# A change to a kernel

A Trainium2 kernel in raw Bass. Each change is traced through the code before it is run; then its result is given, and at the end why.

## The inputs

From the reference program:

~~~python
D_MODEL = 1024
BATCH = 1
SEQ = 1024
DEPTH = 2
CHUNK = 64
N_META = 16
Q_BLOCK = 128
A_HEADS = 4
A_DH = 64
A_DV = 2 * A_DH
A_QK = A_HEADS * 2 * A_DH
A_W = A_HEADS * A_DV
B_HEADS = 8
B_DH = 64
B_W = B_HEADS * B_DH
EVEN_W = A_W + B_W
EVEN_SPLITS = (A_QK, A_QK, A_W, A_W, B_W, B_W, B_W, B_W)
EVEN_IN = 2 * A_QK + 2 * A_W + 4 * B_W
C_HEADS = 8
C_NOPE = 128
C_ROPE = 64
C_DV = 128
C_QK = C_NOPE + C_ROPE
Q_LORA = 512
KV_LORA = 256
C_W = C_HEADS * C_DV
ODD_SPLITS = (Q_LORA, KV_LORA, C_ROPE, C_W)
ODD_IN = Q_LORA + KV_LORA + C_ROPE + C_W
ROPE_THETA = 10000.0
LN_EPS = 1e-5
RMS_EPS = 1e-6
ALPHA = (2.0 * DEPTH) ** 0.25
BETA = (8.0 * DEPTH) ** -0.25
N_EVEN = (DEPTH + 1) // 2
N_ODD = DEPTH // 2
kernel_name = "hybrid_diff_stickbreak_mla_streaming"
_drawn_inputs = setup_inputs
def setup_inputs(seed: int = 0) -> dict:
    key = jax.random.key(seed)
    k = jax.random.split(key, 18)
    n = jax.random.normal
    f32 = jnp.float32
    return {
        "x": n(k[0], (BATCH, SEQ, D_MODEL), f32),
        "meta": n(k[1], (N_META, D_MODEL), f32),
        "ln_g": 1.0 + 0.02 * n(k[2], (DEPTH, D_MODEL), f32),
        "ln_b": 0.02 * n(k[3], (DEPTH, D_MODEL), f32),
        "ev_w_in": n(k[4], (N_EVEN, D_MODEL, EVEN_IN), f32) * D_MODEL ** -0.5,
        "ev_w_out": n(k[5], (N_EVEN, EVEN_W, D_MODEL), f32) * (EVEN_W ** -0.5 * BETA),
        "ev_lam_q1": 0.1 * n(k[6], (N_EVEN, A_DH), f32),
        "ev_lam_k1": 0.1 * n(k[7], (N_EVEN, A_DH), f32),
        "ev_lam_q2": 0.1 * n(k[8], (N_EVEN, A_DH), f32),
        "ev_lam_k2": 0.1 * n(k[9], (N_EVEN, A_DH), f32),
        "ev_subln": 1.0 + 0.02 * n(k[10], (N_EVEN, A_DV), f32),
        "od_w_in": n(k[11], (N_ODD, D_MODEL, ODD_IN), f32) * D_MODEL ** -0.5,
        "od_q_norm": 1.0 + 0.02 * n(k[12], (N_ODD, Q_LORA), f32),
        "od_w_uq": n(k[13], (N_ODD, Q_LORA, C_HEADS * C_QK), f32) * Q_LORA ** -0.5,
        "od_kv_norm": 1.0 + 0.02 * n(k[14], (N_ODD, KV_LORA), f32),
        "od_w_ukv": n(k[15], (N_ODD, KV_LORA, C_HEADS * (C_NOPE + C_DV)), f32) * KV_LORA ** -0.5,
        "od_w_out": n(k[16], (N_ODD, C_W, D_MODEL), f32) * (C_W ** -0.5 * BETA),
    }
def setup_inputs(seed=0):
    import zlib
    import numpy as np
    out = dict(_drawn_inputs(seed))
    spreads = {}
    factors = {'meta': 4.227,
     'ev_lam_q1': 64.0,
     'ev_lam_k1': 6.28,
     'ev_lam_q2': 4.479,
     'ev_lam_k2': 8.0,
     'ev_subln': 8.0,
     'od_q_norm': 8.0,
     'od_w_uq': 2.98,
     'od_kv_norm': 8.0}
    for name, (base, spread) in spreads.items():
        noise = np.random.default_rng([zlib.crc32(name.encode()), seed]).standard_normal(out[name].shape)
        drawn = base * np.exp(spread * noise) if base else spread * noise
        out[name] = jnp.asarray(drawn.astype(out[name].dtype))
    for name, factor in factors.items():
        out[name] = (out[name] * factor).astype(out[name].dtype)
    return out
~~~

## The kernel

This version passes the check below. Parts that the changes do not touch are left out, as marked.

~~~python
import concourse.bass as bass
from concourse import mybir
from collections import namedtuple
from contextlib import ExitStack
import math
import numpy as np
F32 = mybir.dt.float32
F32R = mybir.dt.float32r
BF16 = mybir.dt.bfloat16
ALU = mybir.AluOpType
ACT = mybir.ActivationFunctionType
AX_X = mybir.AxisListType.X
META, SEQ, D = 16, 1024, 1024
TOK = META + SEQ
KD = D // 128
CHUNK = 64
# ... lines 17 to 19 left out
NB = SEQ // 128
A_UNITS, B_UNITS, HEADS = 4, 4, 8
UNITS = A_UNITS + B_UNITS
X_FIRST = {(k0, c0): n for n, (k0, _, c0, _) in enumerate(X_PIECES)}
DH = 64
SCALE64 = DH ** -0.5
SLOPES = [2.0 ** (-8.0 * (h + 1) / A_UNITS) for h in range(A_UNITS)]
# ... lines 27 to 32 left out
NRING = 3
SCORE_BANKS = ((2, 3, 4), (2, 3, 4))
TURN_BANKS = ((5, 6), (5, 6), (5, 6))
META_Q = NB
# ... lines 37 to 45 left out
    return list(CHUNKS)
def query_cols(i):
    return (0, META) if i == META_Q else (META + 128 * i, 128)
# ... lines 49 to 62 stand in the diff
LAT_NORMS = [(kind, c) for kind in ("ncq", "nckv") for c in range(len(CHUNKS))]
LAT_NORM_AT = {s: n for n, s in enumerate(LAT_NORMS)}
NO_HI = ("v0", "vn", "cq", "ckv")
KT_OF = {"q0": KD, "k0": KD, "v0": KD, "g0": KD, "cq": KD, "ckv": KD, "kpe": KD, "g1": KD,
         "kn": KVL_T, "vn": KVL_T, "qn": QL_T, "qr": QL_T}
def proj(kind, u):
    return [("P", kind, u, c) for c in range(len(CHUNKS))]
def between(a, b):
    return [step for pair in zip(a, b) for step in pair]
# ... lines 72 to 85 stand in the diff
P_OWNER = ["pool" if GROUPS[g][1] == "C" else "dve"
           for g, i, slot in TSTEPS]
FIRST_B = min(t for t in range(len(TSTEPS)) if GROUPS[TSTEPS[t][0]][1] == "B")
def kind_of(t):
    return GROUPS[TSTEPS[t][0]][1]
def unit_groups(layer, u):
    return [g for g in range(len(GROUPS)) if GROUPS[g][0] == layer and GROUPS[g][2] == u]
def chunk_of(i):
    q0, _ = query_cols(i)
    return next(c for c, (c0, w) in enumerate(CHUNKS) if q0 + 128 <= c0 + w)
# ... lines 96 to 151 left out
OUT_TILES = [[k for k in order if k < KD - 1] + [KD - 1] for order in WO_ORDER]
EARLY_WO = 4
FILLS = [O_STEPS[:2], O_STEPS[NB + 1:NB + 1 + 2]]
WO_OWNER = [["dve" if k in (1,2,) else "pool" for k in range(KD)], ["dve" if k % 3 == 1 else "pool" for k in range(KD)]]
TABLE_NS = 1283
NEAR = {"pe": 0, "act": 0, "dve": 0, "pool": 0, "sp": 0}
RANK = {"pe": "SXTVp", "act": "TSEYQPW", "dve": "PTSMCYFWO", "pool": "CDGQVWO", "sp": "FLO"}
class Lines:
    def __init__(self, banks, table):
        self.table = table
        self.lines, self.ended, self.turns, self.turned = {}, {}, [], {}
# ... lines 163 to 165 left out
    def put(self, engine, line, step, ns, after=(), tail=0, table=None):
        self.lines.setdefault((engine, line), []).append((step, ns, [k for k in after if k], tail, table))
    def load(self, table):
        return TABLE_NS if table not in (None, self.table) else 0
    def put_turned(self, step, *parts):
        self.turned[step] = parts
# ... lines 172 to 174 left out
        if any(key not in self.ended for key in after):
            return None
        return max([self.free[engine]] + [self.ended[key] + 60 * (key[0] != engine) for key in after])
    def run(self):
        while True:
            best = None
            for engine in RANK:
                heads = []
                for rank, line in enumerate(RANK[engine]):
                    steps = self.lines.get((engine, line))
                    at = self.begins(engine, line, steps[0][2]) if steps else None
# ... lines 186 to 188 left out
                if heads:
                    first = min(heads)[0] + NEAR[engine]
                    at, rank, line = min((h for h in heads if h[0] <= first), key=lambda h: h[1])
# ... lines 192 to 195 left out
            at, engine, line = best
            step, ns, _, tail, table = self.lines[engine, line].pop(0)
# ... lines 198 to 209 left out
def first_tiles(i):
    return (i + 2) // 2
def weave(layer):
    L = Lines(len(TURN_BANKS[layer]), "exp" if layer else None)
    units = range(HEADS if layer else UNITS)
    groups = [g for u in units for g in unit_groups(layer, u)]
# ... lines 216 to 220 left out
        c0, w = CHUNKS[c]
# ... lines 222 to 233 left out
    for n, s in enumerate(s_steps):
        _, t, m, c = s
        g, i, slot = TSTEPS[t]
        _, kind, u, head, _ = GROUPS[g]
        chunks = score_chunks(i)
        w = chunks[c][1]
        after = [freed(s_steps[n - len(banks)])] if n >= len(banks) else []
# ... lines 241 to 259 left out
        if c == len(chunks) - 1 and m == maps_of(kind) - 1:
# ... lines 261 to 263 left out
            elif kind == "C":
                L.put("dve", "C", ("C", t), 260, [("act", ("E", t, 0))], 90)
                cut = META + 128 * first_tiles(i) if slot else 0
                if slot:
                    L.put("pool", "C", ("C", t, 0), 0.84 * cut + 184, [("dve", ("C", t))], 70)
                L.put("pool", "C", ("C", t), 0.84 * (n_all - cut) + 184, [("dve", ("C", t))], 70)
            else:
                L.put("dve", "C", ("C", t), 2.45 * n_all + 50, [("act", s), emptied(g)], 90)
    ring, stored = [], []
    for g in groups:
# ... lines 274 to 296 stand in the diff
        over = ("dve", ("Y", g - 1)) if g > groups[0] else None
# ... lines 298 to 304 stand in the diff
                                            evacuated(("P", "g0", u, max(chunk_of(i) for i in blocks)))], 70)
                if u < UNITS - 1:
                    L.put("sp", "F", y, 65, [("pool", y)], 2500)
                    stored.append(y)
        elif kind == "C":
            L.put("dve", "Y", y, 330, [("pe", ring[-1]), ("sp", ("L", u)) if u else None], 90)
# ... lines 311 to 314 left out
        if kind == "A" and g == unit_groups(0, u)[-1]:
# ... lines 316 to 319 left out
        if kind == "C" and g == unit_groups(1, u)[-1] and u + 1 < HEADS:
# ... lines 321 to 324 left out
    def weight(n):
        kind, u = WEIGHTS[n]
# ... lines 327 to 329 left out
        stored = []
        if kind == "y":
            stored = [("sp", ("Y", unit_groups(layer, UNITS - 2)[-1]))]
# ... lines 333 to 341 left out
    for at, k in enumerate(WO_ORDER[layer]):
# ... lines 343 to 365 left out
    for s in within:
        _, kind, u, c = s
        c0, w = CHUNKS[c]
        before = [read(within[turn[s] - 2])] if turn[s] >= 2 else []
# ... lines 370 to 388 left out
        if kind not in NO_HI:
            wait = []
            if kind == "g0" and c == 0 and u >= 1:
                wait = [("dve", ("P", "rms0", u - 1, 2)) if u - 1 < A_UNITS else ("pool", ("Y", unit_groups(0, u - 1)[-1]))]
# ... lines 393 to 412 left out
        if kind in ("q0", "qr"):
            L.put("pool", "Q", s, 1400 if kind == "q0" else 900, [("dve", s)], 70)
        if kind in ("v0", "vn") and c == 2:
# ... lines 416 to 455 left out
    for layer in range(2):
# ... lines 457 to 522 left out
T_TURN, RING, _t, _r = {}, {}, 0, 0
# ... lines 524 to 526 left out
        T_TURN[_s] = _t
        _t += 1
    if _s[0] == "T":
        T_TURN[_s[1], _s[2]] = _t
# ... lines 531 to 537 left out
T_BANK, T_BEFORE, _had = [], [], {}
# ... lines 539 to 550 left out
STORES = [s for s in ORDER["sp"] if s[0] in ("F", "Y")]
STORE_AT = {s: n for n, s in enumerate(STORES)}
# ... lines 553 to 562 left out
def trunk_kernel(nc, ht, x, meta, w0, wo0, w1, wuq_n, wuq_r, wukv, wo1, lng, lnb, lam, subln,
# ... lines 564 to 568 left out
    with ctx:
        def sem(name):
            return ctx.enter_context(nc.semaphore(name))
        def sb(name, shape, dt, where=ctx):
            return where.enter_context(nc.sbuf_tensor(name, shape, dt))
# ... lines 574 to 578 left out
        eye = sb("eye", [128, 128], F32)
# ... lines 580 to 585 left out
        st = ExitStack()
        kst = sb("kst", [128, 2, 2, TOK], F32R, st)
        ot = sb("ot", [128, TOK], F32, st)
        vtok = sb("vtok", [128, 2, 2, 9, 128], F32R, st)
        qst = sb("qst", [128, 2, 2, TOK], F32R, st)
        vt = sb("vt", [128, TOK], F32, st)
        gate = sb("gate", [128, TOK], F32, st)
        sq = sb("sq", [128, TOK], F32, st)
# ... lines 594 to 600 stand in the diff
        st2 = ExitStack()
        xin = sb("xin", [128, KD, TOK], F32, st2)
        st2.close()
        ring = sb("ring", [128, NRING, 2, 512], F32R, st)
        tb = sb("tb", [128, 2, 2, TOK], F32, st)
        pb = sb("pb", [128, 2, 2, TOK], F32, st)
        st.close()
        st = ExitStack()
# ... lines 609 to 611 left out
        st.close()
        st = ExitStack()
        h1t = sb("h1t", [128, 2, KD, TOK], F32R, st)
# ... lines 615 to 621 stand in the diff
        st2 = ExitStack()
        lraw = sb("lraw", [128, QL_T + KVL_T, TOK], F32, st2)
        gtmp = sb("gtmp", [128, 2, TOK], F32, st2)
        st2.close()
        st.close()
        st = ExitStack()
# ... lines 628 to 637 left out
        kpe = sb("kpe", [128, TOK], F32R, st)
# ... lines 639 to 642 left out
        st = ExitStack()
# ... lines 644 to 649 left out
        bank = [ctx.enter_context(nc.psum_tensor(f"bank{n}", [128, 512], F32)) for n in range(8)]
        PO = bank[7]
        lat = {"ncq": (0, QL_T, 1), "nckv": (QL_T, KVL_T, 1 + QL_T)}
        L0T = dict(ring=ring, pb=pb, vtok=vtok, vt=vt, gate=gate, ot=ot)
        L1T = dict(ring=ring1, pb=pb1, vtok=vtok1, vt=vt1, gate=gate1, ot=ot1)
# ... lines 655 to 660 stand in the diff
        names = """consts const_pool x_in_0 x_in_1 x_in_2 x_in_3 x_in_4 x_in_5 x_in_6 x_in_7 x_hi x_split
            w_raw_0 w_raw_1 w_ready y_split wo_hi wo_split_pool wo_split_dve
            wo_in_0 wo_in_1 wo_in_2 wo_in_3 wo_in_4 wo_in_5 wo_in_6 wo_in_7 proj_done proj_hi proj_evac proj_read rotated rms_log rms_inverse q_copied lat_sq lat_add lat_sum lat_root lat_norm lat_split
            s_done s_free_dve s_free_act max_ready exp_done inverted v_cleared v_stepped y_gated p_ready_dve p_ready_pool
            tr_done tr_hi tr_lo pv_done o_tmp o_evac sq_done unit_done y_stored_0 y_stored_1
# ... lines 666 to 668 left out
        S = {n: sem(n) for n in names}
# ... lines 670 to 677 left out
        def slot(name, n):
            return S[f"{name}_{n % 2}"]
        def arrived(eng, name, n):
            eng.wait_ge(slot(name, n), 16 * (n // 2 + 1))
# ... lines 682 to 685 left out
        lo_hi = lambda ap: ap.bitcast(F32)
# ... lines 687 to 708 left out
        LAST0 = last_turn("g0", UNITS - 1)
        LAST1 = last_turn("qn", HEADS - 1)
        def last_store(layer):
# ... lines 712 to 718 stand in the diff
                while issued[0] <= min(upto, len(WEIGHTS) - 1):
                    n = issued[0]
# ... lines 721 to 732 left out
                    sp.dma_start(dst, src).then_inc(slot("w_raw", n), 16)
                    issued[0] += 1
            def out_weight(layer, k):
                if layer == 0 and k == 0:
                    sp.wait_ge(S["s_done"], S_CHUNK[GROUP_STEPS[unit_groups(0, UNITS - 2)[-1]][-1], 0, 2] + 1)
                if layer == 0 and k == 2:
                    g = unit_groups(0, UNITS - 2)[-1]
                    sp.wait_ge(S["pv_done"], RING[g, len(turns_of(GROUPS[g][4])) - 1] + 1)
# ... lines 741 to 759 left out
            for s in ORDER["sp"]:
# ... lines 761 to 764 left out
                if s[0] == "P":
                    if s == ("P", "cq", 0, 0):
                        sp.wait_ge(S["tr_lo"], T_TURN[("O", 0, NB - 1), 1] + 1)
                        all_arrived(sp, "h_stored", NB)
                        sp.dma_start(ropet[:, :, :], rope).then_inc(S["rope_in"], 16)
                    if s[1] == "g1" and s[3] == len(CHUNKS) - 1:
                        sp.wait_ge(S["proj_evac"], EVAC_AT[s])
                        sp.dma_start(gd[s[2], :, META:TOK], gtmp[:, s[2] % 2, META:TOK]).then_inc(slot("g_stored", s[2]), 16)
                if s in STORE_AT:
# ... lines 774 to 777 left out
                    else:
                        layer, kind, u, head, _ = GROUPS[s[1]]
# ... lines 780 to 785 left out
                    sp.dma_start(dst, src).then_inc(slot("y_stored", STORE_AT[s]), 16)
                if s[0] == "L":
                    if s[1] == 0:
                        all_arrived(sp, "g_stored", HEADS)
                    else:
                        sp.wait_ge(S["o_evac"], unit_groups(1, s[1] - 1)[-1] + 1)
                    sp.dma_start(gate1[:, META:TOK], gd[s[1], :, META:TOK]).then_inc(S["g_loaded"], 16)
# ... lines 793 to 820 left out
        def _(pool):
            step = [0]
# ... lines 823 to 874 left out
            def clear_meta_values(layer):
# ... lines 876 to 882 left out
                    ins = nc.gpsimd.tensor_scalar(bufs(layer)["vtok"][:, :, part, 0, :],
                                                  eye[:, :].unsqueeze(1).to_broadcast([128, 2, 128]), 0.0, 0.0,
                                                  ALU.mult, ALU.mult)
# ... lines 886 to 888 left out
                if layer:
                    pool.wait_ge(S["v_cleared"], 2)
                    one_row = eye[DH:128, DH:DH + NB].unsqueeze(2).to_broadcast([128 - DH, NB, CHUNK])
                    for h in range(2):
                        to = qpe[DH:128, h, 1, META:TOK].rearrange("p (b two c) -> p b two c", two=2, c=CHUNK)
# ... lines 894 to 910 left out
            def copy_queries(s):
# ... lines 912 to 916 left out
                for m in range(2):
                    if kind == "q0":
                        to, from_ = qst[64:128, m, :, cc], qst[0:64, m, :, cc]
                    elif m == 0:
                        to, from_ = qpe[64:128, m, 0, cc], qpe[0:64, m, 0, cc]
                    else:
                        to, from_ = qpe[0:64, m, 0, cc], qpe[64:128, m, 0, cc]
# ... lines 924 to 928 left out
            def hide_keys():
                settled()
                all_arrived(pool, "h_stored", NB)
                one_row = eye[DH:128, DH:DH + NB].unsqueeze(2).to_broadcast([128 - DH, NB, CHUNK])
                to = kpe2[DH:128, META:TOK].rearrange("p (b two c) -> p b two c", two=2, c=CHUNK)
                nc.gpsimd.tensor_scalar(kpe2[DH:128, 0:META], eye[DH:128, 0:META], 0.0, 1.0, ALU.mult, ALU.mult)
                for half in range(2):
                    ins = nc.gpsimd.tensor_scalar(to[:, :, half, :], one_row, MASKED * half, 1.0, ALU.mult, ALU.mult)
                ins.then_inc(S["hide_rows"], 1)
                pool.wait_ge(S["hide_rows"], 1)
            def step_values(u):
# ... lines 940 to 942 left out
                pool.wait_ge(S["tr_done"], T_TURN["VT", 0, u - 1, 2] + 1)
                if u > A_UNITS + 1:
                    pool.wait_ge(S["o_evac"], unit_groups(0, u - 2)[-1] + 1)
# ... lines 946 to 954 left out
                pool.wait_ge(S["v_stepped"], u - A_UNITS + 1)
            def gate_group(g):
                _, _, u, _, blocks = GROUPS[g]
# ... lines 958 to 966 left out
            cleared = [0]
            weighted = [0]
# ... lines 969 to 978 stand in the diff
                        clear_meta_values(1)
                if s[0] == "P" and s[1] in ("q0", "qr"):
                    copy_queries(s)
                if s[0] == "LM" and s[3] == LAT_TILES[s[1]] - 2:
                    (t0, nt, _), (c0, w) = lat[s[1]], CHUNKS[s[2]]
                    tiles, cc = slice(t0, t0 + nt), slice(c0, c0 + w)
                    pool.wait_ge(S["lat_norm"], LAT_NORM_AT[s[1:3]] + 1)
                    split(big[:, 0, tiles, cc], big[:, 1, tiles, cc], lraw[:, tiles, cc]).then_inc(S["lat_split"], 1)
# ... lines 987 to 1006 left out
                if s[0] == "O":
                    layer, b = s[1], s[2]
                    n = O_AT[s]
                    from_ = split_[0]
# ... lines 1011 to 1014 left out
        def p_ready(eng, t, less=0):
            eng.wait_ge(S["p_ready_" + P_OWNER[t]], P_COUNT[t] - less)
        def p_free(eng, g):
            if g >= 2:
                eng.wait_ge(S["tr_done"], LAST_T[g - 2] + 1)
# ... lines 1020 to 1042 stand in the diff
            def split_x():
                for n, (k0, kn, c0, w) in enumerate(X_PIECES):
                    if n == len(X_PIECES) - 2:
# ... lines 1046 to 1048 left out
                    A(big[:, 0, ks, c0:c0 + w], xin[:, ks, c0:c0 + w], ACT.Copy).then_inc(S["x_hi"], 1)
            def square(kind, c, j):
                t0, nt, _ = lat[kind]
                c0, w = CHUNKS[c]
                if c == 0 and j == 0:
                    act.wait_ge(S["proj_evac"], last_evac(*(("cq", QL_T - 1) if kind == "ncq" else ("ckv", KVL_T - 1))))
                    act.wait_ge(S["proj_evac"], last_evac("kpe", 0))
# ... lines 1056 to 1064 left out
            def root(kind, c):
                src = lat_bank(kind, c)[:, 0:CHUNKS[c][1]]
                act.wait_ge(S["lat_sum"], LAT_NORM_AT[kind, c] + 1)
                A(src, src, ACT.Sqrt, bias=eps[:, 0:1], scale=1.0 / (128 * lat[kind][1])).then_inc(S["lat_root"], 1)
            def evacuate(s):
# ... lines 1070 to 1083 left out
                elif kind == "g0":
                    if c == 0 and u >= 1:
                        if u - 1 < A_UNITS:
                            act.wait_ge(S["proj_evac"], last_evac("rms0", u - 1))
                        else:
                            act.wait_ge(S["y_gated"], GATED[unit_groups(0, u - 1)[-1]])
# ... lines 1090 to 1117 left out
            def inverse_root(u):
                act.wait_ge(S["rms_log"], len(CHUNKS) * (u + 1))
                A(sq[:, :], sq[:, :], ACT.Exp, scale=-0.5).then_inc(S["rms_inverse"], 1)
            def out_weight(layer, k):
# ... lines 1122 to 1124 left out
                A(wok[:, 0, k, :], raw_out(layer, k), ACT.Copy).then_inc(S["wo_hi"], 1)
            def turned_v(s):
                _, layer, u, k = s
                if k == 0 and u >= 2:
                    g = unit_groups(layer, u - 2)[-1]
                    act.wait_ge(S["pv_done"], RING[g, len(turns_of(GROUPS[g][4])) - 1] + 1)
                if k == 0 and u == 0:
                    act.wait_ge(S["v_cleared"], layer + 1)
# ... lines 1133 to 1144 stand in the diff
                b = S_CHUNK[t, 0, c]
                act.wait_ge(S["s_done"], b + 1)
                src = bank[S_BANK[b]][0:rows, 0:w]
                A(tb[0:rows, t // 2 % 2, t % 2, c0:c0 + w], src, ACT.Sigmoid, scale=-SCALE64).then_inc(S["s_free_act"], 1)
            def exps(t, m):
                g, i, slot = TSTEPS[t]
                layer, kind, u, head, _ = GROUPS[g]
# ... lines 1152 to 1158 stand in the diff
                        all_arrived(act, "g_stored", HEADS)
                    p_free(act, g)
                act.wait_ge(S["max_ready"], STATS_DONE[t, m])
                if kind == "A":
                    A(tb[0:rows, t % 2, m, 0:n], tb[0:rows, t % 2, m, 0:n], ACT.Exp, bias=st_(6 + m, 7 + m),
                      scale=SLOPES[u], accum_out=st_(8 + m, 9 + m)).then_inc(S["exp_done"], 1)
                    return
                for c, (c0, w) in enumerate(score_chunks(i)):
                    b = S_CHUNK[t, 0, c]
                    A(weights_of(1, slice(0, 128), g, slot, c0, c0 + w), bank[S_BANK[b]][:, 0:w], ACT.Exp, bias=st_(6, 7),
                      scale=SCALE192, accum_out=st_(8 + c, 9 + c)).then_inc(S["s_free_act"], 1)
# ... lines 1170 to 1185 stand in the diff
            def norm_block(s):
                _, layer, b = s
                n = O_AT[s]
                rows = META if b == META_Q else 128
# ... lines 1190 to 1193 left out
            def store_block(s):
# ... lines 1195 to 1204 left out
                act.dma_start(dst[128 * b:128 * b + 128, a:D], (res1 if layer else res)[:, n % 2, a:D])\
                    .then_inc(slot("h_stored", NB * layer + b), 16)
            def turned_h(s):
                b = s[2]
                c0, w = query_cols(b)
                for k in range(2):
                    t = T_TURN[s, k]
                    act.wait_ge(S["tr_done"], t + 1)
                    A(h1t[:, 0, 4 * k:4 * k + 4, c0:c0 + w],
                      bank[T_BANK[t]][:, :].rearrange("p (j c) -> p j c", j=4)[:, :, 0:w], ACT.Copy).then_inc(S["tr_hi"], 1)
# ... lines 1215 to 1218 left out
            for s in ORDER["act"]:
# ... lines 1220 to 1244 left out
                elif s[0] == "SQ":
                    act.wait_ge(S["o_evac"], unit_groups(0, s[1])[-1] + 1)
                    if s[1] >= 1:
                        act.wait_ge(S["unit_done"], s[1])
                    if s[1] == A_UNITS - 1:
                        act.wait_ge(S["tr_done"], T_TURN["VT", 0, A_UNITS, 2] + 1)
# ... lines 1251 to 1264 left out
        def _(dve):
            V = nc.vector
            step = [0]
            def then(ins):
                step[0] += 1
                ins.then_inc(S["dve_step"], 1)
                dve.wait_ge(S["dve_step"], step[0])
            def constants():
                dve.wait_ge(S["consts"], 16 * N_CONSTS)
                for j in range(2):
                    then(V.tensor_tensor_reduce(out=lamv[:, 2 * j, :], in0=lamv[:, 2 * j, :], in1=lamv[:, 2 * j + 1, :],
                                                scale=1.0, scalar=0.0, op0=ALU.mult, op1=ALU.add,
# ... lines 1277 to 1372 left out
            def normalise(kind, c, k):
                t0, nt, _ = lat[kind]
                c0, w = CHUNKS[c]
                dve.wait_ge(S["dve_step"], step[0])
# ... lines 1377 to 1382 left out
            def turned_v(s):
                dve.wait_ge(S["tr_hi"], T_TURN[s] + 1)
                for dst, hi, src in v_parts(s, 1):
                    ins = V.tensor_tensor(dst, src, lo_hi(hi), ALU.subtract)
                ins.then_inc(S["tr_lo"], 1)
            def scores(t, m, c):
                g, i, slot = TSTEPS[t]
# ... lines 1390 to 1396 stand in the diff
                b = S_CHUNK[t, m, c]
                if kind == "C" and c == 0 and t - 4 >= FIRST_C:
                    p_ready(dve, t - 4)
                dve.wait_ge(S["s_done"], b + 1)
                src = bank[S_BANK[b]][0:rows, 0:w]
# ... lines 1402 to 1408 left out
                else:
                    step[0] += 1
                    V.reduce_max(mx, src, AX_X).then_inc(S["dve_step"], 1)
            def maxima(t, m):
                g, i, slot = TSTEPS[t]
# ... lines 1414 to 1420 stand in the diff
                    dve.wait_ge(S["s_free_dve"], S_FREED[S_CHUNK[t, m, n - 1]])
                else:
                    dve.wait_ge(S["dve_step"], step[0])
                nm, mx = st_(6 + m, 7 + m), st_(3 * m, 3 * m + 1)
                factor = SLOPES[u] if kind == "A" else SCALE192
                if n > 1:
                    mx = st_(3 * m, 3 * m + n)
                    V.tensor_tensor_reduce(out=mx, in0=mx, in1=mx, scale=-0.5 * factor, scalar=3.0e38, op0=ALU.add,
                                           op1=ALU.min, accum_out=nm).then_inc(S["max_ready"], 1)
                else:
                    V.tensor_scalar(nm, mx, -factor, None, ALU.mult).then_inc(S["max_ready"], 1)
            def weights(t):
# ... lines 1433 to 1439 stand in the diff
                if kind != "C":
                    p_free(dve, g)
# ... lines 1442 to 1448 left out
                elif kind == "B":
# ... lines 1450 to 1453 left out
                    k0 = TOK - 128 if i == META_Q else TOK - n
# ... lines 1455 to 1461 left out
                    else:
                        V.reciprocal(st_(13, 14), st_(8, 9)).then_inc(S["inverted"], 1)
# ... lines 1464 to 1473 stand in the diff
                c0, w = group_cols(g)
                O = B["ot"]
                if kind == "A":
                    if u >= 1 and g == unit_groups(0, u)[0]:
                        arrived(dve, "y_stored", STORE_AT["F", u - 1])
                    dve.wait_ge(S["pv_done"], RING[g, len(turns_of(blocks)) - 1] + 1)
                    V.tensor_copy(O[:, c0:c0 + w], PO[:, 0:w]).then_inc(S["o_evac"], 1)
                    return
# ... lines 1482 to 1488 stand in the diff
                    rows = slice(DH * head, DH * head + DH)
                    dve.wait_ge(S["o_tmp"], B_GROUPS.index(g) + 1)
                    for i in blocks:
                        q0, rows_ = query_cols(i)
                        at = slice(q0 - c0, q0 - c0 + (META if i == META_Q else 128))
# ... lines 1494 to 1498 left out
                else:
                    dve.wait_ge(S["g_loaded"], 16 * (u + 1))
                    dve.wait_ge(S["pv_done"], RING[g, len(turns_of(blocks)) - 1] + 1)
                    V.tensor_tensor(O[:, c0:c0 + w], PO[:, 0:w], gate1[:, c0:c0 + w], ALU.mult).then_inc(S["o_evac"], 1)
# ... lines 1503 to 1511 left out
            def add_block(s):
# ... lines 1513 to 1522 left out
                if n - (NB + 1) * layer >= 2:
# ... lines 1524 to 1526 left out
                    if layer == 0:
                        dve.wait_ge(S["tr_done"], T_TURN[before, 1] + 1)
# ... lines 1529 to 1548 left out
            def norm_block(s):
# ... lines 1550 to 1561 left out
                cuts = (0, D // 2, D) if n == 2 * NB else (0, D)
# ... lines 1563 to 1566 left out
            def turned_h(s):
                b = s[2]
                c0, w = query_cols(b)
                for k in range(2):
                    t = T_TURN[s, k]
                    dve.wait_ge(S["tr_hi"], t + 1)
                    V.tensor_tensor(h1t[:, 1, 4 * k:4 * k + 4, c0:c0 + w],
                                    bank[T_BANK[t]][:, :].rearrange("p (j c) -> p j c", j=4)[:, :, 0:w],
                                    lo_hi(h1t[:, 0, 4 * k:4 * k + 4, c0:c0 + w]), ALU.subtract).then_inc(S["tr_lo"], 1)
# ... lines 1576 to 1619 left out
        def _(pe):
            mm = nc.tensor.matmul
# ... lines 1622 to 1634 left out
            def project(s):
# ... lines 1636 to 1639 left out
                rhs, k0 = rhs_of(kind)
                if c == 0:
                    pe.wait_ge(S["w_ready"], WEIGHT_AT[kind, u] + 1)
                if kind == "cq" and u == 0:
                    pe.wait_ge(S["tr_lo"], T_TURN[("O", 0, (c0 + w - 1 - META) // 128), 1] + 1)
# ... lines 1645 to 1673 left out
            def turn_v(s):
# ... lines 1675 to 1678 left out
                if layer == 0 and u >= A_UNITS:
                    pe.wait_ge(S["v_stepped"], u - A_UNITS + 1)
# ... lines 1681 to 1683 left out
                    v = bufs(layer)["vt"]
                t = T_TURN[s]
# ... lines 1686 to 1692 stand in the diff
                g, i, slot = TSTEPS[t]
                layer, kind, u, head, _ = GROUPS[g]
# ... lines 1695 to 1707 left out
                if kind == "C":
                    if t == FIRST_C:
                        pe.wait_ge(S["hide_rows"], 2)
                    prods = [(qh[:, a, qc], kh[:, u % 2, b_, c0:c0 + w]) for a, b_ in ((0, 0), (0, 1), (1, 0))]
                    prods += [(qpe[:, u % 2, a, qc], (kpe, kpe2)[a][:, c0:c0 + w]) for a in (0, 1)]
                else:
                    j = m if kind == "A" else head
                    prods = [(qst[:, j, a, qc], kst[:, u % 2, j, c0:c0 + w]) for a in (0, 1)]
                for k, (l, r) in enumerate(prods):
                    ins = mm(dst, l, r, start=(k == 0), stop=(k == len(prods) - 1))
                ins.then_inc(S["s_done"], 1)
            def turn_weights(g, k):
# ... lines 1720 to 1769 stand in the diff
            def out_block(s):
                _, layer, b = s[:3]
# ... lines 1772 to 1775 left out
                elif n in (0, NB + 1):
                    pe.wait_ge(S["proj_evac"], last_evac("qn", HEADS - 1) if layer else last_evac("g0", UNITS - 1))
# ... lines 1778 to 1781 left out
                tiles = OUT_TILES[layer]
                turns = [(half, k) for k in tiles for half in range(2)] if s[:3] in FILLS[layer] else \
# ... lines 1784 to 1798 left out
            def turn_h(s):
# ... lines 1800 to 1803 left out
                if b == META_Q:
                    pe.wait_ge(S["y_gated"], GATED[unit_groups(0, UNITS - 1)[-1]])
                for k in range(2):
                    t = T_TURN[s, k]
                    pe.wait_ge(S["tr_lo"], T_BEFORE[t] + 1)
# ... lines 1809 to 1853 left out
def kernel(**inputs):
# ... lines 1855 to 1858 left out
    def tiles(w):
# ... lines 1860 to 1864 left out
    part = {"A": [0, 512, 1024, 1536], "B": [2048, 2560, 3072, 3584]}
# ... lines 1866 to 1909 left out
~~~

## The check

Each version is built for the chip and then run in the instruction-level simulator with its race detector on. The run must end, and the outputs must be finite and agree with the reference within bounds. A version can fail by a data race, a semaphore race, a deadlock, NaN or inf, wrong values, a read of memory that it has not written, or a refusal by the build. The simulator fills memory that was never written with NaN and refuses most reads of bytes that still belong to an earlier tile.

## Change 1, to the kernel above

~~~diff
--- before.py
+++ after.py
@@ -49,14 +49,15 @@
 def proj_cols(s):
     c0, w = CHUNKS[s[3]]
     return (META, w - META) if s[1] in ("g1", "qn", "qr") and s[3] == 0 else (c0, w)
+def pair_of(blocks):
+    return blocks[-2:]
+def width_of(blocks):
+    return 256 + META * (blocks[0] == META_Q)
 def turns_of(blocks):
-    if blocks == [META_Q]:
-        return [[0]]
     top = blocks[-1] + 1
     return [[0]] + [[a, a + 1] for a in range(1, top, 2)]
 def group_of(layer, b):
-    blocks = [META_Q] if b == META_Q else [b // 2 * 2, b // 2 * 2 + 1]
-    return [g for g in unit_groups(layer, UNITS - 1) if GROUPS[g][4] == blocks][-1]
+    return [g for g in unit_groups(layer, UNITS - 1) if b in GROUPS[g][4]][-1]
 def maps_of(kind):
     return 2 if kind == "A" else 1
 LAT_TILES = {"ncq": QL_T, "nckv": KVL_T}
@@ -72,14 +73,15 @@
 def make_groups():
     groups, tsteps = [], []
     pairs = [[2 * j, 2 * j + 1] for j in range(NB // 2)]
+    firsts = [[META_Q] + pairs[0]] + pairs[1:]
     for u in range(A_UNITS):
-        groups += [(0, "A", u, 0, b) for b in [[META_Q]] + pairs]
+        groups += [(0, "A", u, 0, b) for b in firsts]
     for u in range(A_UNITS, UNITS):
-        groups += [(0, "B", u, m, b) for b in [[META_Q]] + pairs for m in range(2)]
+        groups += [(0, "B", u, m, b) for b in firsts for m in range(2)]
     for u in range(HEADS):
         groups += [(1, "C", u, 0, b) for b in pairs]
     for g, group in enumerate(groups):
-        tsteps += [(g, i, slot) for slot, i in enumerate(group[4])]
+        tsteps += [(g, i, 2 if i == META_Q else i % 2) for i in group[4]]
     return groups, tsteps
 GROUPS, TSTEPS = make_groups()
 GROUP_STEPS = {g: [t for t in range(len(TSTEPS)) if TSTEPS[t][0] == g] for g in range(len(GROUPS))}
@@ -274,23 +276,21 @@
         _, kind, u, head, blocks = GROUPS[g]
         turns = turns_of(blocks)
         for k, tiles in enumerate(turns):
-            n, cols = 0, 0
-            wide = META if blocks == [META_Q] else 256
-            for tile in tiles:
-                n += sum(not (i != META_Q and tile > i + 1) for i in blocks)
-                cols += wide if tile <= blocks[0] + 1 else 128
+            n = sum(tile == 0 if i == META_Q else tile <= i + 1 for tile in tiles for i in blocks)
+            cols = sum(width_of(blocks) if tile == 0 else 256 if tile <= pair_of(blocks)[0] + 1 else 128 for tile in tiles)
             turned_v = ("pe", ("VT", layer, u, 2)) if k == 0 and g == unit_groups(layer, u)[0] else None
             full, part = [made(t) for t in GROUP_STEPS[g]], []
             if kind == "C":
                 full, part = full[:1] + [("pool", ("C", GROUP_STEPS[g][1], 0))], full[1:]
-            late = part if part and any(tile > first_tiles(blocks[1]) for tile in tiles) else []
+            late = part if part and any(tile > first_tiles(blocks[-1]) for tile in tiles) else []
             L.put("pe", "T", ("T", g, k), 109 * n, ([turned_v] + full if k == 0 else []) + late, 170)
             step = ("T", g, k)
             used = ("pe", ring[-NRING]) if len(ring) >= NRING else None
-            L.put_turned(step, ("act", "T", step, 0.86 * cols + 60, [("pe", step), used], 100),
+            L.put_turned(step, ("act", "T", step, (0.86 * cols + 150) * (2 if tiles == [0] and kind != "B" else 1),
+                                [("pe", step), used], 100),
                          ("dve", "T", step, 1.08 * cols + 60, [("act", step)], 90))
             x = ("X", g, k)
-            L.put("pe", "X", x, (2 if kind == "B" else 3) * 0.46 * cols + 20 * n,
+            L.put("pe", "X", x, (1 if tiles == [0] else 2 if kind == "B" else 3) * (0.46 * cols + 10 * len(tiles)),
                   [("dve", ("T", g, k)), ("dve", ("Y", g - 1)) if k == 0 and g > groups[0] else None], 170)
             ring.append(x)
         y = ("Y", g)
@@ -298,7 +298,7 @@
         if kind == "B":
             L.put("act", "Y", y, 300, [("pe", ring[-1]), over], 100)
             L.put("dve", "Y", y, 600, [("act", y), ("sp", ("F", A_UNITS - 1)) if u == A_UNITS else None,
-                                       ("sp", ("Y", g - 9) if u == UNITS - 1 else stored[-2]) if head == 0 and len(stored) > 1
+                                       ("sp", ("Y", g - 7) if u == UNITS - 1 else stored[-2]) if head == 0 and len(stored) > 1
                                        else None], 90)
             if head:
                 L.put("pool", "G", y, 700, [("dve", y), evacuated(("P", "g0", u, min(chunk_of(i) for i in blocks))),
@@ -594,7 +594,7 @@
         st2 = ExitStack()
         lamv = sb("lamv", [128, 4, DH], F32, st2)
         st2.close()
-        otmp = sb("otmp", [64, 256], F32, st)
+        otmp = sb("otmp", [64, 256 + META], F32, st)
         vlast = sb("vlast", [64, 2, 2, NB + 1], F32, st)
         mask = sb("mask", [128, 128], BF16, st)
         distt = sb("distt", [128, TOK], F32, st)
@@ -615,7 +615,7 @@
         st2 = ExitStack()
         sb("pad_to_res", [128, 2, D], F32, st2)
         res = sb("res", [128, 2, D], F32, st2)
-        sb("pad_to_tb", [128, 236 + TOK // 2 + 64], F32, st2)
+        sb("pad_to_tb", [128, 236 + META + TOK // 2 + 64], F32, st2)
         xres = sb("xres", [128, 2, D], F32, st2)
         lngb = sb("lngb", [128, 2, D], F32, st2)
         st2.close()
@@ -655,6 +655,9 @@
         def bufs(layer):
             return L1T if layer else L0T
         def weights_of(layer, rows, g, slot, a, b):
+            if layer == 0 and slot == 2:
+                flat = pb[rows, g % 2, :, :].rearrange("p s c -> p (s c)")
+                return flat[:, TOK - META + a:TOK - META + b]
             if layer == 0:
                 return pb[rows, g % 2, slot, a:b]
             return pb1[rows, g % 2, PB_COLS[0] * slot + a:PB_COLS[0] * slot + b]
@@ -712,7 +715,8 @@
             return STORE_AT["Y", unit_groups(layer, UNITS - 2)[-1]]
         def group_cols(g):
             blocks = GROUPS[g][4]
-            return (0, META) if blocks == [META_Q] else (META + 128 * blocks[0], 256)
+            first = META + 128 * pair_of(blocks)[0]
+            return (0, width_of(blocks)) if blocks[0] == META_Q else (first, 256)
         @block.sync
         def _(sp):
             def weights(upto):
@@ -969,10 +973,10 @@
             split_out = [0]
             split_weights(0)
             for s in ORDER["pool"]:
+                if s == ("P", "kpe", 0, 0):
+                    hide_keys()
                 if s == ("P", "v0", 0, 0):
                     clear_meta_values(0)
-                if s == ("P", "kpe", 0, 0):
-                    hide_keys()
                 if s[0] == "W":
                     split_weights(s[1])
                     if s[1] == WEIGHT_AT["qn", 0]:
@@ -1020,23 +1024,31 @@
         def turn_extent(g, k):
             blocks = GROUPS[g][4]
             tiles = turns_of(blocks)[k]
-            if blocks == [META_Q]:
-                return META, META
             if tiles == [0]:
-                return 128, 256
-            return 128, (384 if tiles[-1] == blocks[-1] + 1 else 512)
+                return width_of(blocks)
+            return 384 if tiles[-1] == blocks[-1] + 1 else 512
         def v_parts(s, part):
             _, layer, u, k = s
             tiles = V_TILES[k]
             a, b = tiles[0], tiles[-1] + 1
             src = bank[T_BANK[T_TURN[s]]][:, 0:384].rearrange("p (t d) -> p t d", t=3)
             v = bufs(layer)["vtok"]
-            cuts = [(slice(0, META), 0, 1), (slice(0, 128), 1, 3)] if k == 0 else [(slice(0, 128), 0, 3)]
+            low, mid, high = slice(0, META), slice(32, 32 + META), slice(64, 64 + META)
             if layer == 1 or u < A_UNITS:
-                return [(v[rows, u % 2, part, a + i:a + j, :], v[rows, u % 2, 0, a + i:a + j, :], src[rows, i:j, :])
-                        for rows, i, j in cuts]
-            return [(v[rows, u % 2, m, a + i:a + j, DH * part:DH * part + DH], v[rows, u % 2, m, a + i:a + j, 0:DH],
-                     src[rows, i:j, DH * m:DH * m + DH]) for m in range(2) for rows, i, j in cuts]
+                if k == 0 and part == 0:
+                    return [(v[rows, u % 2, 0, 0, :], None, src[low, 0, :]) for rows in (low, mid)] + \
+                        [(v[:, u % 2, 0, 1:b, :], None, src[:, 1:3, :])]
+                if k == 0:
+                    return [(v[high, u % 2, 0, 0, :], v[low, u % 2, 0, 0, :], src[low, 0, :]),
+                            (v[:, u % 2, 1, 1:b, :], v[:, u % 2, 0, 1:b, :], src[:, 1:3, :])]
+                return [(v[:, u % 2, part, a:b, :], v[:, u % 2, 0, a:b, :], src)]
+            half = slice(DH * part, DH * part + DH)
+            metas = [(v[rows, u % 2, :, 0, half], v[low, u % 2, :, 0, 0:DH],
+                      src[low, 0, :].rearrange("p (m d) -> p m d", m=2)) for rows in (low, mid)]
+            i = 1 if k == 0 else 0
+            return (metas if k == 0 else []) + \
+                [(v[:, u % 2, m, a + i:b, half], v[:, u % 2, m, a + i:b, 0:DH], src[:, i:, DH * m:DH * m + DH])
+                 for m in range(2)]
         @block.scalar
         def _(act):
             A = nc.scalar.activation
@@ -1133,12 +1145,15 @@
                 act.wait_ge(S["tr_done"], T_TURN[s] + 1)
                 for dst, _, src in v_parts(s, 0):
                     ins = A(dst, src, ACT.Copy)
+                if layer == 0 and k == 0 and A_UNITS <= u < A_UNITS + 2:
+                    rows = slice(64, 64 + META)
+                    ins = A(vtok[rows, u % 2, 0, 0, :], bank[T_BANK[T_TURN[s]]][rows, 0:128], ACT.Copy, scale=0.0)
                 ins.then_inc(S["tr_hi"], 1)
             def sigmoids(t, c):
                 g, i, slot = TSTEPS[t]
                 if GROUPS[g][1] != "B":
                     return
-                rows = META if i == META_Q else 128
+                rows = 128
                 c0, w = score_chunks(i)[c]
                 if c == 0:
                     p_ready(act, max(t - 4, FIRST_B - 1))
@@ -1152,7 +1167,7 @@
                 if kind == "B":
                     return
                 n = keys_of(i)
-                rows = META if i == META_Q else 128
+                rows = 128
                 st_ = lambda a, b: stat[0:rows, t % 4, a:b]
                 if kind == "C":
                     if t == FIRST_C:
@@ -1170,16 +1185,23 @@
             def turned_weights(g, k):
                 R = bufs(GROUPS[g][0])["ring"]
                 t, r = T_TURN[g, k], RING[g, k]
-                rows, w = turn_extent(g, k)
+                w = turn_extent(g, k)
                 if r >= NRING:
                     act.wait_ge(S["pv_done"], r - NRING + 1)
                 act.wait_ge(S["tr_done"], t + 1)
-                A(R[0:rows, r % NRING, 0, 0:w], bank[T_BANK[t]][0:rows, 0:w], ACT.Copy).then_inc(S["tr_hi"], 1)
+                src = bank[T_BANK[t]]
+                if k:
+                    A(R[:, r % NRING, 0, 0:w], src[:, 0:w], ACT.Copy).then_inc(S["tr_hi"], 1)
+                    return
+                for rows, from_ in ([(slice(0, 128), slice(0, 128))] if GROUPS[g][1] == "B" else
+                                    [(slice(0, 64), slice(0, 64)), (slice(64, 128), slice(0, 64))]):
+                    ins = A(R[rows, r % NRING, 0, 0:w], src[from_, 0:w], ACT.Copy)
+                ins.then_inc(S["tr_hi"], 1)
             def output(g):
                 _, kind, _, _, blocks = GROUPS[g]
                 if kind != "B":
                     return
-                w = META if blocks == [META_Q] else 256
+                w = width_of(blocks)
                 act.wait_ge(S["pv_done"], RING[g, len(turns_of(blocks)) - 1] + 1)
                 act.wait_ge(S["o_evac"], g)
                 A(otmp[:, 0:w], PO[64:128, 0:w], ACT.Copy).then_inc(S["o_tmp"], 1)
@@ -1390,7 +1412,7 @@
                 kind = GROUPS[g][1]
                 if kind == "B":
                     return
-                rows = META if i == META_Q else 128
+                rows = 128
                 mx = stat[0:rows, t % 4, 3 * m + c:3 * m + c + 1]
                 chunks = score_chunks(i)
                 c0, w = chunks[c]
@@ -1414,7 +1436,7 @@
                 layer, kind, u, head, _ = GROUPS[g]
                 if kind == "B":
                     return
-                rows = META if i == META_Q else 128
+                rows = 128
                 n = len(score_chunks(i))
                 st_ = lambda a, b: stat[0:rows, t % 4, a:b]
                 if kind == "A":
@@ -1433,7 +1455,7 @@
                 g, i, slot = TSTEPS[t]
                 layer, kind, u, head, _ = GROUPS[g]
                 n = keys_of(i)
-                rows = META if i == META_Q else 128
+                rows = 128
                 st_ = lambda a, b: stat[0:rows, t % 4, a:b]
                 P = weights_of(layer, slice(0, rows), g, slot, 0, n)
                 chunks = score_chunks(i)
@@ -1464,10 +1486,13 @@
             def turned_weights(g, k):
                 R = bufs(GROUPS[g][0])["ring"]
                 t, r = T_TURN[g, k], RING[g, k]
-                rows, w = turn_extent(g, k)
+                w = turn_extent(g, k)
                 dve.wait_ge(S["tr_hi"], t + 1)
-                V.tensor_tensor(R[0:rows, r % NRING, 1, 0:w], bank[T_BANK[t]][0:rows, 0:w],
-                                lo_hi(R[0:rows, r % NRING, 0, 0:w]), ALU.subtract).then_inc(S["tr_lo"], 1)
+                to, from_ = R[:, r % NRING, 1, 0:w], slice(0, 128)
+                if k == 0:
+                    to, from_ = R[32:32 + META, r % NRING, 0, 0:w], slice(0, META)
+                V.tensor_tensor(to, bank[T_BANK[t]][from_, 0:w], lo_hi(R[from_, r % NRING, 0, 0:w]), ALU.subtract)\
+                    .then_inc(S["tr_lo"], 1)
             def output(g):
                 layer, kind, u, head, blocks = GROUPS[g]
                 B = bufs(layer)
@@ -1482,7 +1507,7 @@
                 if kind == "C":
                     arrived(dve, "y_stored", STORE_AT["Y", g - 4] if u == HEADS - 1 else STORE_AT["Y", g] - 2)
                 if kind == "B":
-                    n = STORE_AT["Y", g - 9 - head] + 2 if u == UNITS - 1 else STORE_AT["Y", g + 1 - head]
+                    n = STORE_AT["Y", g - 7 - head] + 2 if u == UNITS - 1 else STORE_AT["Y", g + 1 - head]
                     arrived(dve, "y_stored", n - 2)
                     if g == unit_groups(0, A_UNITS)[0]:
                         arrived(dve, "y_stored", n - 1)
@@ -1686,7 +1711,7 @@
                 if T_BEFORE[t] is not None:
                     pe.wait_ge(S["tr_lo"], T_BEFORE[t] + 1)
                 for j, tile in enumerate(V_TILES[k]):
-                    c0, _ = (0, META) if tile == 0 else (META + 128 * (tile - 1), 128)
+                    c0 = 0 if tile == 0 else META + 128 * (tile - 1)
                     ins = nc.tensor.transpose(bank[T_BANK[t]][:, 128 * j:128 * j + 128], v[:, c0:c0 + 128], eye[:, :])
                 ins.then_inc(S["tr_done"], 1)
             def scores(t, m, c):
@@ -1720,50 +1745,55 @@
                 layer, kind, u, head, blocks = GROUPS[g]
                 t = T_TURN[g, k]
                 if k == 0:
-                    for slot, t_ in enumerate(GROUP_STEPS[g]):
-                        p_ready(pe, t_, int(kind == "C" and slot == 1))
-                if kind == "C" and any(tile > first_tiles(blocks[1]) for tile in turns_of(blocks)[k]):
+                    for t_ in GROUP_STEPS[g]:
+                        p_ready(pe, t_, int(kind == "C" and TSTEPS[t_][2] == 1))
+                if kind == "C" and any(tile > first_tiles(blocks[-1]) for tile in turns_of(blocks)[k]):
                     p_ready(pe, GROUP_STEPS[g][1])
                 if T_BEFORE[t] is not None:
                     pe.wait_ge(S["tr_lo"], T_BEFORE[t] + 1)
                 at = 0
                 for tile in turns_of(blocks)[k]:
-                    for slot, i in enumerate(blocks):
-                        if i != META_Q and tile > i + 1:
+                    for t_ in GROUP_STEPS[g]:
+                        _, i, slot = TSTEPS[t_]
+                        if tile > (0 if i == META_Q else i + 1):
                             continue
-                        rows = META if i == META_Q else 128
-                        k0, wide = (0, META if i == META_Q else 128) if tile == 0 else (META + 128 * (tile - 1), 128)
-                        ins = nc.tensor.transpose(bank[T_BANK[t]][0:wide, at:at + rows],
-                                                  weights_of(layer, slice(0, rows), g, slot, k0, k0 + wide), eye[0:rows, 0:rows])
-                        at += rows
+                        wide = META if i == META_Q else 128
+                        k0 = 0 if tile == 0 else META + 128 * (tile - 1)
+                        from_ = weights_of(layer, slice(0, 128), g, slot, k0, k0 + 128)
+                        ins = nc.tensor.transpose(bank[T_BANK[t]][:, at:at + 128], from_, eye[:, :])
+                        at += wide
                 ins.then_inc(S["tr_done"], 1)
             def product(g, k):
                 layer, kind, u, head, blocks = GROUPS[g]
                 B = bufs(layer)
                 turns = turns_of(blocks)
-                w_all = META if blocks == [META_Q] else 256
+                w_all = width_of(blocks)
                 t, r = T_TURN[g, k], RING[g, k]
                 pe.wait_ge(S["tr_hi"], t + 1)
                 if k == 0 and g >= 1:
                     pe.wait_ge(S["o_evac"], g)
                 if k == 0 and g == unit_groups(layer, u)[0]:
                     pe.wait_ge(S["tr_lo"], T_TURN["VT", layer, u, 2] + 1)
+                v = B["vtok"]
+                if k == 0:
+                    pe.wait_ge(S["tr_lo"], t + 1)
+                    mm(PO[:, 0:w_all], v[:, u % 2, head, 0, :], B["ring"][:, r % NRING, 0, 0:w_all], start=True,
+                       stop=False).then_inc(S["pv_done"], 1)
+                    return
                 for part in (0, 1):
                     if part == 1:
                         pe.wait_ge(S["tr_lo"], t + 1)
                     at = 0
                     for tile in turns[k]:
-                        wide = w_all if (tile == 0 or tile <= blocks[0] + 1) else 128
+                        wide = 256 if tile <= pair_of(blocks)[0] + 1 else 128
                         o0 = w_all - wide
-                        rows = META if blocks == [META_Q] else 128
-                        v = B["vtok"]
                         if kind == "B":
-                            prods = [v[0:rows, u % 2, head, tile, :]]
+                            prods = [v[:, u % 2, head, tile, :]]
                         else:
-                            prods = [v[0:rows, u % 2, a, tile, :] for a in ((0,) if part else (0, 1))]
+                            prods = [v[:, u % 2, a, tile, :] for a in ((0,) if part else (0, 1))]
                         for j, l in enumerate(prods):
-                            ins = mm(PO[:, o0:o0 + wide], l, B["ring"][0:rows, r % NRING, part, at:at + wide],
-                                     start=(k == 0 and tile == turns[0][0] and part == 0 and j == 0),
+                            ins = mm(PO[:, o0:o0 + wide], l, B["ring"][:, r % NRING, part, at:at + wide],
+                                     start=False,
                                      stop=(k == len(turns) - 1 and tile == turns[k][-1] and part == 1))
                         at += wide
                 ins.then_inc(S["pv_done"], 1)
~~~

### Trace

1. Hunks in diff order.
   - `pair_of`, `width_of`, `turns_of`, `group_of`: group shape helpers.
   - `make_groups`: META_Q joins the first pair as `[8, 0, 1]`; the META step gets slot 2.
   - `weave`: costs, tile counts, and `g - 9` becomes `g - 7`.
   - `otmp` grows to 272 columns and `pad_to_tb` by META.
   - `weights_of`: slot 2 lies in `pb` at flat column 1024.
   - `group_cols`: columns 0..272 for the first group.
   - Pool loop: two `if`s swap places.
   - `turn_extent`, `v_parts`, ACT `turned_v`: tile 0 of V stored in several row bands of `vtok`.
   - `rows = 128` in sigmoid, exp, scores, maxima and weights.
   - ACT and DVE `turned_weights`, `output`: ring rows for tile 0, and `otmp` width.
   - DVE `output`: store index.
   - PE `turn_v`, `turn_weights`, `product`: full 128-row transposes and one matmul for tile 0.

2. Group shapes. For `[8, 0, 1]`, `top` = 2, so the turns are `[[0],[1,2]]`. For `[6, 7]`, `top` = 8 and the turns are `[[0],[1,2],[3,4],[5,6],[7,8]]`. The width is 256 + 16 = 272, or 256. Layer 0 keeps 9 steps per A unit and 18 per B unit. A single-tile group no longer exists, so the last turn is never turn 0.

3. Does slot 2 collide in `pb`? One partition of `pb[rows, g % 2]` is 2 x 1040 = 2080 elements. META's 16 keys go to flat 1024..1040, the tail of slot 0. In group `[8,0,1]` block 0 uses 0..144 of slot 0, and block 1 uses 1040..1312. Even block 6 needs only 16 + 896 = 912 columns of slot 0. The writes are disjoint, and `p_free(dve, g)` orders them behind the transposes of g-2.

4. PE reads `weights_of(..., k0, k0 + 128)` for META: flat 1024..1152, that is, 16 META columns and 112 of slot 1. Are those 112 written? Block 1 writes 272 columns, and PE waits `p_ready` for every `t_` in the group before its first transpose. Closed by that loop.

5. PSUM layout of turn 0: META's transpose fills columns 0..128 and `at` advances 16; block 0 fills 16..144; block 1 fills 144..272. The overlap is overwritten in order on PE, and the Trainium skill's PSUM page has matmul writes landing in issue order. `turn_extent` gives 272. Turn 1: tile 1 gives 256 columns, tile 2 gives 128, total 384, matching `tiles[-1] == blocks[-1] + 1`.

6. Ring rows, kinds A and C. ACT copies source rows 0..64 to ring rows 0..64 and again to 64..128. DVE, after `tr_hi`, writes the low part of rows 0..16 into rows 32..48. V must then hold hi at 0..16, hi at 32..48, lo at 64..80, and zero elsewhere. `v_parts` writes `low` and `mid` from part 0 and `high` as part 1. `clear_meta_values` zeroes all 128 rows of tile 0 for both u % 2. The sum is hi·hi + lo·hi + hi·lo, and finite ring rows meet zeros.

7. Kind B. Ring rows are a full hi copy with lo over rows 32..48. V has `[hi | lo]` at `low` and `mid`. Do rows 64..80 still hold lo from the A units? They would for `vtok[.., 0, 0, :]`, and the new `scale=0.0` activation clears them at u = 4 and u = 5, one for each parity. Its source, bank rows 64..80, is a finite transpose of `sq`. The A units now write only index 0 there, so head 1 keeps its initial clear. The readers of u-2 are held off by the `pv_done` wait at `k == 0 and u >= 2`. Closed.

8. Operands. DVE `tensor_tensor` here takes one PSUM and one SBUF input, so neither the two-PSUM rule nor the quadrant hang applies. Output starts are 0, 32 and 64, and ACT's 0 to 64 shift is at a quadrant boundary. `hi` is None only for part 0, where ACT ignores it; DVE always calls with part 1.

9. Product. Turn 0 waits `tr_hi`, `tr_lo` and, for g >= 1, `o_evac`, then does one `start=True` matmul over the whole width, incrementing `pv_done` once. Later matmuls use `start=False` inside the columns just written: tile 1 at o0 = 16 wide 256, tile 2 at o0 = 144 wide 128. `stop` comes on the last tile with part 1. `v[:, u % 2, head, 0, :]` is index 0 for A and C. The per-turn counts still fit `RING`.

10. Semaphore order in `turned_weights`: two ACT copies carry one increment on the second. The skill gives ACT strict FIFO, and the regions belong to one ring slot whose reuse waits `pv_done`. DVE's ring write is seen by PE through `tr_lo`. The next user of the bank waits `tr_lo` through `T_BEFORE`.

11. Stores. A B unit now has 8 groups and, except for the last unit, 4 stores. For u = 7, the same block's head-1 group in u = 6 is g - head + 1 - 8 = g - 7 - head, as written. For the other units n - 2 covers the store four back by parity; n - 4 has the same slot. The first B group also waits n - 1, the last F. Store n reuses a slot only after DVE saw n - 2, so the `y_stored` counts do not mix. `weave` uses g - 7 with head 0, consistently.

12. Space overlay. kst, ot, vtok, qst, vt, gate and sq sum to 68352 B; otmp 1024, vlast 144, mask 256 and distt 4160 bring it to 73936, and ring adds 12288 to reach 86224. The alias side is 66560 + 8192 + 8192 + (236 + 520 + 64)·4 = 86224. Both move by 64 B, so `xres` still sits on `tb`. `lngb` ends at 102672, before `pb` at 102928.

13. The swapped `if`s test different values of `s`, so nothing reorders. B output on META uses q0 - c0 = 0..16 and block 0 uses 16..144; `otmp` has 272 columns.

14. Does the score matmul write 128 rows for META? `rows = 128` now reads the full bank, while `qc` and `dst` are in left-out lines. `chunk_of` takes `q0 + 128` for META as well, and the old `turn_v` already read 128 columns for its META tile; both fit a 128-wide `qc`, but this does not prove it. If `qc` were 16 wide, rows 16..127 would be unwritten at t = 0. With a 128-wide one the extra rows are finite queries and are dropped by step 5's overwrite.

15. Weighing: buffers, counts, overlay and zero bands agree with the new grouping. The riskiest new access is PE's 128-column read of slot 2 across into slot 1, closed by the `p_ready` loop over all the group's steps. The remaining doubt is the unseen score rows, which would show as a read of unwritten PSUM. The forecast is a pass.

Verdict before the run: it passes the check (chance of passing: 77 in 100).

### Result

The version passed the check. It also gave the right result on a Trainium2 chip.

## Why change 1 passed

A near version read memory that it had not written, or went out of bounds:

~~~text
RuntimeError: Attempt to read data for sbuf tensor ring (id: 29) accessed memory that's potentially conflicting with
  - xin (line 573, 
~~~

From that version to this one:

~~~diff
--- before.py
+++ after.py
@@ -616,5 +616,5 @@
         sb("pad_to_res", [128, 2, D], F32, st2)
         res = sb("res", [128, 2, D], F32, st2)
-        sb("pad_to_tb", [128, 236 + TOK // 2 + 64], F32, st2)
+        sb("pad_to_tb", [128, 236 + META + TOK // 2 + 64], F32, st2)
         xres = sb("xres", [128, 2, D], F32, st2)
         lngb = sb("lngb", [128, 2, D], F32, st2)
@@ -1194,7 +1194,7 @@
                     A(R[:, r % NRING, 0, 0:w], src[:, 0:w], ACT.Copy).then_inc(S["tr_hi"], 1)
                     return
-                ins = A(R[0:META, r % NRING, 0, 0:w], src[0:META, 0:w], ACT.Copy)
-                if GROUPS[g][1] != "B":
-                    ins = A(R[64:64 + META, r % NRING, 0, 0:w], src[0:META, 0:w], ACT.Copy)
+                for rows, from_ in ([(slice(0, 128), slice(0, 128))] if GROUPS[g][1] == "B" else
+                                    [(slice(0, 64), slice(0, 64)), (slice(64, 128), slice(0, 64))]):
+                    ins = A(R[rows, r % NRING, 0, 0:w], src[from_, 0:w], ACT.Copy)
                 ins.then_inc(S["tr_hi"], 1)
             def output(g):
~~~

The place most easily broken is turn 0's product. In every group it now contracts over every ring row: `mm(PO[:, 0:w_all], v[:, u % 2, head, 0, :], B["ring"][:, r % NRING, 0, 0:w_all], ...)`, although only a few 16-row bands carry META values. The zeros that `clear_meta_values`, and for the B units the `scale=0.0` copy, put in `vtok` cancel the other rows arithmetically, but the matmul still reads their bytes.

Here ACT's `turned_weights` therefore writes all 128 rows. For B it copies rows 0 to 128. For A and C it copies source rows 0 to 64 twice, into rows 0 to 64 and 64 to 128. DVE then overwrites rows 32 to 48 with the low part, and PE waits on `tr_lo` before the matmul. The source is fully written too, because each transpose goes to `bank[T_BANK[t]][:, at:at + 128]`.

The near version's ACT wrote only rows 0 to 16 and, outside B, 64 to 80; with DVE's 32 to 48 the rest was untouched. `xin` is allocated and closed just before `ring`, so `ring` takes over its bytes. The message names `ring` conflicting with `xin`; the reading instruction is not printed, but among the printed readers of `ring` only turn 0's product reads rows that the near version had not written. The other hunk, `pad_to_tb`, moves `xres`, which the printed part of the message does not name. The deciding rule comes from the stated check: most reads of bytes that still belong to an earlier tile are refused, and the message shows that this read of `ring` was.

The trace in hindsight. Step 6 decided it: "ACT copies source rows 0..64 to ring rows 0..64 and again to 64..128" is the write that the near version lacked. It argued from finite values meeting zeros and did not ask whose bytes the other rows would be. Step 15 instead ranked the slot 2 read as riskiest; that read is closed by the `p_ready` loop.

Step 12: "otmp 1024" and "to reach 86224" are the sizes before the change, to which the step then adds with "Both move by 64 B". With 272 columns `otmp` is 1088 B and both sides reach 86288; their equality stands, and the later 102672 and 102928 already include the 64 B.

Step 14 rested on left-out lines for `qc` and `dst`. The pass shows that no unwritten score row was read; how wide `qc` and `dst` are stands in the left-out lines.

To carry over. When a matmul contracts over all 128 partitions with zeros on one operand, check that the other operand's remaining rows are also written under its own name, since zero weights do not stop the read of an earlier tile's bytes.
